# A change to a kernel

A Trainium2 kernel in Tile. Each change is traced through the code before it is run; then its result is given, and at the end why.

## The inputs

From the reference program:

~~~python
D_MODEL = 1024
BATCH = 1
SEQ = 512
DEPTH = 1
CTX_LEN = 256
GRID_W = 64
CHUNK = 128
RET_HEADS = 4
RET_DK = 256
RET_DV = 256
RET_W = RET_HEADS * RET_DK
ML_HEADS = 4
ML_DK = 256
ML_DV = 256
ML_W = ML_HEADS * ML_DK
CONV_W = 3
N_ML_GATES = 4 * ML_HEADS
N_GROUPS = 4
EXP_PER_GROUP = 8
N_EXPERTS = N_GROUPS * EXP_PER_GROUP
TOP_K = 2
D_EXPERT = 512
MOE_BLOCK = 128
DN_ALPHA = (2 * DEPTH) ** 0.25
DN_BETA = (8 * DEPTH) ** -0.25
ROPE_BASE = 10000.0
LN_EPS = 1e-5
NEG_INF = -1e30
IN_SIZES = [RET_W, RET_W, RET_W, RET_W, ML_W, ML_W, ML_W, ML_W, N_ML_GATES, D_MODEL, D_MODEL]
IN_COLS = int(sum(IN_SIZES))
IN_SPLITS = np.cumsum(IN_SIZES)[:-1].tolist()
kernel_name = "hybrid_retention_mlstm_hmoe_dit"
F32 = jnp.float32
_first_inputs = setup_inputs
_narrow_inputs = setup_inputs
~~~

The reference program's inputs, by name, type and shape:

~~~text
x: float32 [1, 512, 1024]
c: float32 [1, 1024]
ctx: float32 [1, 256, 1024]
c_ctx: float32 [1024]
w_ada: float32 [1, 1024, 6144]
b_ada: float32 [1, 6144]
w_in: float32 [1, 1024, 10256]
b_mgate: float32 [1, 16]
ml_conv_w: float32 [1, 3, 2048]
ml_conv_b: float32 [1, 2048]
ret_decay_logit: float32 [1, 2, 4]
w_ret_branch: float32 [1, 1024, 1024]
w_ml_branch: float32 [1, 1024, 1024]
w_out: float32 [1, 1024, 1024]
ln1_g: float32 [1, 1024]
ln1_b: float32 [1, 1024]
w_rg: float32 [1, 1024, 4]
b_rg: float32 [1, 4]
w_re: float32 [1, 1024, 32]
b_re: float32 [1, 32]
w_e1: float32 [1, 32, 1024, 512]
w_e3: float32 [1, 32, 1024, 512]
w_e2: float32 [1, 32, 512, 1024]
ln2_g: float32 [1, 1024]
ln2_b: float32 [1, 1024]
~~~

## The kernel

This version passes the check below. Parts that the changes do not touch are left out, as marked.

~~~python
from contextlib import ExitStack
import numpy as np
import concourse.bass as bass
import concourse.tile as tile
from concourse import mybir
F32 = mybir.dt.float32
F32R = mybir.dt.float32r
BF = mybir.dt.bfloat16
I32 = mybir.dt.int32
AF = mybir.ActivationFunctionType
OP = mybir.AluOpType
AX = mybir.AxisListType
PSUM = bass.MemoryType.PSUM
DRAM = bass.MemoryType.DRAM
P = 128
# ... lines 16 to 18 left out
NK = 8
H = 4
NE = 32
FE = 512
RING = (2, 6, 1)
YB = 3
# ... lines 25 to 45 left out
        np.eye(P, dtype=f),
# ... lines 47 to 54 left out
def build(tc, I, out, dbg=None):
    nc = tc.nc
    V, S, G, PE, SP = nc.vector, nc.scalar, nc.gpsimd, nc.tensor, nc.sync
    ES = ExitStack
    def dump(name, t):
        if dbg is not None and name in dbg:
# ... lines 61 to 81 left out
        V.tensor_scalar(b, v.bitcast(I32), 1, None, op0=OP.logical_shift_right)
# ... lines 83 to 103 left out
        V.tensor_scalar(z, e, 2.0, None, op0=OP.add)
# ... lines 105 to 111 left out
        V.scalar_tensor_tensor(w, w, 1.0, z, op0=OP.add, op1=OP.mult)
        V.tensor_scalar(z, x, 0.0, None, op0=OP.min)
# ... lines 114 to 173 left out
        PE.matmul(ps, lh, rh, start=first, stop=False)
        PE.matmul(ps, lh, rl, start=False, stop=False)
        PE.matmul(ps, ll, rh, start=False, stop=last)
# ... lines 177 to 273 left out
        V.scalar_tensor_tensor(csg, csg, 1.0, pc, op0=OP.add, op1=OP.mult)
        V.tensor_scalar(cs, csg, 0.5, None, op0=OP.mult)
# ... lines 276 to 305 left out
    V.tensor_copy(lg, log_sigmoid(sp0, lg0, [P, 8], tag="lgs"))
# ... lines 307 to 437 left out
    def finish(branch, h, qh, hs, gate, eps, silu):
        st_ = att.tile([P, 2, 2], F32, tag="st", name="st")
        for s in range(2):
            bn = att.tile([P, 6], F32, tag="bn", name="bn")
            V.bn_stats(bn, hs[s])
# ... lines 443 to 445 left out
        for s in range(2):
            V.tensor_scalar(hn[:, s, :], hs[s], st_[:, s, 0:1], rs[:, s:s + 1], op0=OP.subtract, op1=OP.mult)
# ... lines 448 to 551 left out
        for n, (qh, kt) in enumerate(units):
# ... lines 553 to 604 left out
        V.scalar_tensor_tensor(y, t, 1.0, y, op0=OP.add, op1=OP.mult)
# ... lines 606 to 632 left out
    def ml_att(h, nm, gate):
# ... lines 634 to 675 left out
        for n, (qh, kt) in enumerate(units):
# ... lines 677 to 696 left out
            if kt == 5:
                hs = []
                for s in range(2):
# ... lines 700 to 710 left out
                    hs.append(hh)
                finish(1, h, qh, hs, gate, EPS, False)
# ... lines 713 to 799 left out
    slots = []
# ... lines 801 to 805 left out
    def load(n):
# ... lines 807 to 813 left out
        else:
            t = pool.tile([P, 4, D], F32, tag=tag, name="w2")
# ... lines 816 to 864 left out
    V.tensor_scalar(sc2, sc2, 1.0, None, op0=OP.add)
    def rsqrt1(var, eps):
        v = p2.tile([P, 1], F32, tag="rnv", name="rs_v")
        V.tensor_scalar(v, var, eps, None, op0=OP.add)
# ... lines 869 to 888 left out
        live = dict(enumerate(gens))
# ... lines 890 to 930 left out
        V.reduce_max(m, src, axis=AX.X)
# ... lines 932 to 937 left out
        V.reduce_max(mx, c, axis=AX.X)
# ... lines 939 to 998 left out
    def affine(z, st, dst, gain, bias, by=lambda a: a):
        mv, rs = st
        V.scalar_tensor_tensor(by(dst), z, mv[:, 0:1], by(gain), op0=OP.subtract, op1=OP.mult)
        V.scalar_tensor_tensor(dst, dst, rs, bias, op0=OP.mult, op1=OP.add)
    def affine_a(z, st, dst, gain, bias, by=lambda a: a, eng=G):
# ... lines 1004 to 1006 left out
        S.activation(by(dst), z, AF.Identity, bias=nb, scale=rs)
# ... lines 1008 to 1024 left out
        for kt in ks:
# ... lines 1026 to 1058 left out
        V.scalar_tensor_tensor(z, z, rs, l1b, op0=OP.mult, op1=OP.add)
# ... lines 1060 to 1197 left out
        one_hot(sg0[:, 3], 3, 0, 2)
        gather_of(xg, sg0[:, 3], 3)
        run(wts2(), wts3())
    cp = pr.tile([P, 512], F32, tag="ps_t", name="ps_c", bufs=2)[:, 0:NE]
    for b in range(4):
        PE.matmul(cp, ones, Eb[:, b, :], start=(b == 0), stop=(b == 3))
    cnt = moec.tile([P, NE], I32, name="cnt")
    V.tensor_copy(cnt, cp)
    nblk = moec.tile([P, NE], I32, name="nblk")
    V.tensor_scalar(nblk, cnt, 31, None, op0=OP.add)
    V.tensor_scalar(nblk, nblk, 5, None, op0=OP.logical_shift_right)
    ov = p2.tile([P, NE], F32, tag="ov", name="ov", bufs=1)
    V.tensor_scalar(ov, nblk, -2.0, 0.0, op0=OP.add, op1=OP.max)
    V.scalar_tensor_tensor(ov, ov, 0.5, ov, op0=OP.is_gt, op1=OP.add)
    nil = p2.tile([P, NE], F32, tag="nil", name="nil", bufs=1)
    V.memset(nil, 0.0)
    V.tensor_tensor_scan(obase, ov, nil, 0.0, op0=OP.add, op1=OP.add)
    V.tensor_sub(obase, obase, ov)
    V.tensor_scalar(obase, obase, 32.0, 64.0 * NE, op0=OP.mult, op1=OP.add)
    V.tensor_copy(orow, obase)
    wp.close()
    rights.close()
    ring_slots(RING[1], "right", root)
    po.close()
    mo = ES()
    ring_slots(RING[2], "left", mo)
    mr = mo.enter_context(tc.tile_pool(name="mr", bufs=2, side="right", reuse_waits="tile"))
    mb = mo.enter_context(tc.tile_pool(name="mb", bufs=2, reuse_waits="tile"))
    m1p = mo.enter_context(tc.tile_pool(name="m1p", bufs=1, reuse_waits="tile"))
    hps = mo.enter_context(tc.tile_pool(name="hps", bufs=2, space=PSUM))
    tps = mo.enter_context(tc.tile_pool(name="tps", bufs=1, space=PSUM))
    yps = mo.enter_context(tc.tile_pool(name="yps", bufs=1, space=PSUM))
    g2 = m1p.tile([P, 512], F32, name="g2")
    g2q = m1p.tile([P, 256], F32, name="g2q")
    rme = m1p.tile([P, 4, 2], F32, name="rme")
    scat = []
    def gather(e, GN):
        sg = m1p.tile([P, 4, 4, 64], BF, tag="sg", name="sg")[:, :, 0:GN]
        for i in range(4):
            one_hot(sg[:, i], i, e, GN)
        xg = xg_banks(GN, 4 if GN == 4 else 2)
        step = NK // len(xg)
        for j in range(NK):
            for i in range(4):
                for s_ in range(3):
                    PE.matmul(xg[j // step][:, j % step], u2[s_][:, i, j * P:(j + 1) * P], sg[:, i],
                              start=(i == 0 and s_ == 0), stop=(i == 3 and s_ == 2))
        return xg
    def slots_in(xg, n, GN):
        xT = mb.tile([P, NK, 64], F32, tag="xT", name="xT")
        step = 4 if GN == 2 else 2
        for j in range(0, NK, step):
            V.tensor_copy(xT[:, j:j + step, :], xg[j // step][:, :, n, :])
        return xT
    def stored(o):
        for q_ in scat:
            tc.declare_no_dep(o.ins, q_.ins, reason="each slot has its own rows")
        scat.append(o)
    def swiglu(ps):
        t = mr.tile([64, 256], F32, tag="t", name="t")
        S.activation(t, ps[0:64, 0:256], AF.Tanh, scale=0.5)
        V.scalar_tensor_tensor(t, t, 1.0, ps[0:64, 0:256], op0=OP.add, op1=OP.mult)
        V.scalar_tensor_tensor(t, t, 0.5, ps[64:128, 0:256], op0=OP.mult, op1=OP.mult)
        return t
    def turned(h):
        pt = tps.tile([P, 512], F32, tag="tp", name="ps_ht")[:, 0:P].rearrange("p (c s) -> p c s", c=2)
        for c in range(2):
            PE.transpose(pt[:, c, :], h[:, c * P:(c + 1) * P], ident[0:64, 0:64])
        hT = mb.tile([P, 2, 64], F32, tag="hT", name="hT", bufs=4)
        S.activation(hT, pt, AF.Copy)
        return hT
    def hidden(xT, w):
        hs = []
        for b in range(2):
            c = slice(256 * b, 256 * b + 256)
            ps = hps.tile([P, 512], F32, tag="ph", name="ps_h")
            for kt in range(NK):
                if b == 1 and kt == 4:
                    hs[0] = turned(hs[0])
                PE.matmul(ps[0:64, 0:256], xT[:, kt, :], w[0][:, kt, c], start=(kt == 0), stop=(kt == NK - 1))
# ... lines 1278 to 1285 stand in the diff
                    PE.matmul(py[64 * a:64 * a + 64, :], hT[:, kt - 2 * b, :], w2[:, kt, 512 * a:512 * a + 512],
                              start=(kt == 0), stop=(kt == 3))
        def rest():
            half(1, hT)
            V.tensor_mul(yt, py, g2)
        half(0, hs[0])
        hT = turned(hs[1])
        return rest
    def hidden_q(x, w):
        ps = hps.tile([P, 512], F32, tag="ph", name="ps_h")
        for kt in range(NK):
            for a in range(4):
                PE.matmul(ps[32 * a:32 * a + 32, 0:256], x[:, kt, 0:32], w[a // 2][:, kt, 256 * (a % 2):256 * (a % 2) + 256],
                          start=(kt == 0), stop=(kt == NK - 1))
# ... lines 1300 to 1306 stand in the diff
                          w2[:, kt, 256 * a:256 * a + 256], start=(kt == 0), stop=(kt == 3))
        V.tensor_mul(yq, py[:, 0:256], g2q)
    def more(b):
        sb = m1p.tile([P, 4, 64], BF, tag="sb", name="osb", bufs=2)
        V.tensor_tensor(sb, iota[:, 0:64].rearrange("p (o s) -> p o s", o=1).to_broadcast([P, 4, 64]),
                        rme[:, :, b:b + 1].to_broadcast([P, 4, 64]), op=OP.is_equal)
        ps = hps.tile([P, 512], F32, tag="ph", name="ps_or").rearrange("p (j s) -> p j s", j=NK)
        for j in range(NK):
            for i in range(4):
                for s_ in range(3):
                    PE.matmul(ps[:, j], u2[s_][:, i, j * P:(j + 1) * P], sb[:, i],
                              start=(i == 0 and s_ == 0), stop=(i == 3 and s_ == 2))
        xo = mb.tile([P, NK, 64], F32, tag="xo", name="xo")
        S.copy(xo[:, 0:4], ps[:, 0:4])
        V.tensor_copy(xo[:, 4:8], ps[:, 4:8])
        return xo
    def several(e, w, n, xT, yt, yq):
        for b in range(2):
            V.tensor_scalar(rme[:, :, b:b + 1], rm[:, :, e:e + 1], -64.0 * (b + 1), None, op0=OP.add)
        base = nc.values_load(orow[0:1, e:e + 1], min_val=64 * NE, max_val=64 * NE + 1024)
        def few_out(h, q_, row):
            y = yq[:, q_, :]
            output_q(h, w[2], y)
            for a in range(4):
# ... lines 1331 to 1337 stand in the diff
        xo = more(0)
        first = output(hs, w[2], yt)
        with tc.If(n < 4) as three:
            h = hidden_q(xo, w)
            first()
            few_out(h, 0, base)
        with three.Else():
            hs = hidden(xo, w)
            first()
            xo = more(1)
            all_out(hs, 0, base)
            with tc.If(n > 4):
                with tc.If(n < 6) as five:
                    few_out(hidden_q(xo, w), 2, base + 64)
                with five.Else():
                    all_out(hidden(xo, w), 2, base + 64)
        with tc.If(n > 6):
            V.tensor_scalar(rme, rme, -64.0, None, op0=OP.add)
            with tc.For_i(6, n, 2) as i:
                V.tensor_scalar(rme, rme, -64.0, None, op0=OP.add)
                all_out(hidden(more(0), w), 0, base + i * 32 - 64)
    issue = ES()
    issue.enter_context(tc.manual_schedule(engines={EN.SP}))
    for n in range(RING[0], sum(RING)):
        load(n)
    for b in range(2):
        SP.dma_start(g2[64 * b:64 * b + 64, :], mod_d[3, 512 * b:512 * b + 512].rearrange("(o d) -> o d", o=1).to_broadcast([64, 512]))
    for b in range(4):
        SP.dma_start(g2q[32 * b:32 * b + 32, :], mod_d[3, 256 * b:256 * b + 256].rearrange("(o d) -> o d", o=1).to_broadcast([32, 256]))
    groups = {0: 2, 2: 2, **{e: 4 for e in range(4, NE, 4)}}
    start, GN = 0, 2
    xnext = slots_in(xg, 0, 2)
    nb = nc.values_load(nblk[0:1, 0:1], min_val=0, max_val=16)
    sel = m1p.tile([P, 3, 8], F32, name="sel")
    rr = m1p.tile([P, 8, NE], F32, name="rr")
    E8 = Ea.rearrange("p i k e -> p (i k) e")
    for a, src in enumerate((eoff, obase)):
        V.tensor_mul(rr, E8, src.rearrange("p (o e) -> p o e", o=1).to_broadcast([P, 8, NE]))
        V.reduce_sum(sel[:, a, :], rr, axis=AX.X)
    r8 = rank.rearrange("p i k -> p (i k)")
    V.scalar_tensor_tensor(sel[:, 1, :], sel[:, 1, :], -64.0, sel[:, 0, :], op0=OP.add, op1=OP.subtract)
    V.tensor_scalar(sel[:, 2, :], r8, 63.5, None, op0=OP.is_gt)
    V.tensor_mul(sel[:, 1, :], sel[:, 1, :], sel[:, 2, :])
    V.tensor_add(sel[:, 0, :], sel[:, 0, :], sel[:, 1, :])
    V.tensor_add(yrow.rearrange("p i k -> p (i k)"), sel[:, 0, :], r8)
    with tc.manual_schedule(engines={EN.PE}):
        for e in range(NE):
            w = W.pop(e)
            n = nb
            if e + 1 < NE:
                nb = nc.values_load(nblk[0:1, e + 1:e + 2], min_val=0, max_val=16)
            yt = mr.tile([P, 512], F32, tag="yt", name="yt", bufs=YB)
            yq = mr.tile([P, 4, 256], F32, tag="yq", name="yq")
            xT = xnext
            if e + 1 in groups:
                start = e + 1
                GN = groups[start]
                xg = gather(start, GN)
            if e + 1 < NE:
                xnext = slots_in(xg, e + 1 - start, GN)
            with tc.If(n < 3) as one:
                output(hidden(xT, w), w[2], yt)()
            with one.Else():
                several(e, w, n, xT, yt, yq)
            for m in range(3):
                load(3 * e + m + sum(RING))
            stored(SP.dma_start(y_d[e * 64:e * 64 + 64, :].rearrange("s (a f) -> a s f", a=2), yt))
    issue.close()
    def slot(n, name):
        pool, tag = slots[n % sum(RING)]
        return pool.tile([P, 4, D], F32, tag=tag, name=name)
    x1 = slot(96, "x1")
    SP.dma_start(x1, x1_d.rearrange("(i p) d -> p i d", p=P))
    l2 = slot(97, "l2")
    for a, name in enumerate(("ln2_g", "ln2_b")):
        SP.dma_start(l2[:, a, :], I[name][0:1, :].to_broadcast([P, D]))
    ys = [slot(98 + k, "ys") for k in range(2)]
    p2 = mb
    dg = l2[:, 2, :].rearrange("p (a q) -> p a q", q=P)
    for i in range(4):
        for k in range(2):
            V.tensor_scalar(dg[:, 2 * i + k, :], ident, wk[:, i, k:k + 1], None, op0=OP.mult)
    for i in range(4):
        for k in range(2):
            G.indirect_dma_start(out=ys[k][:, i, :], out_offset=None, in_=y_d,
                                 in_offset=bass.IndirectOffsetOnAxis(ap=yrow[:, i, k:k + 1], axis=0),
                                 bounds_check=64 * NE + 1535, oob_is_err=False)
    zs = []
    for i in range(4):
        banks = ((gps, "g0"), (gps, "g1")), ((gps, "g2"), (gps, "g3")), ((hps, "ph"), (hps, "ph")), ((yps, "py"), (tps, "tp"))
        zs.append([pool.tile([P, 512], F32, tag=tag, name="ps_z") for pool, tag in banks[i]])
        for c, ps in enumerate(zs[i]):
            PE.matmul(ps, ident, x1[:, i, 512 * c:512 * c + 512], start=True, stop=False)
    def total(i):
        for k in range(2 if i else 1):
            for c, ps in enumerate(zs[i]):
                PE.matmul(ps, dg[:, 2 * i + k, :], ys[k][:, i, 512 * c:512 * c + 512], start=False, stop=(k == 1 or i == 0))
        if i == 0:
            for c, ps in enumerate(zs[i]):
                h = slice(512 * c, 512 * c + 512)
                V.scalar_tensor_tensor(x1[:, i, h], ys[1][:, i, h], wk[:, i, 1:2], ps, op0=OP.mult, op1=OP.add)
            zs[i] = [x1[:, i, 0:512], x1[:, i, 512:1024]]
        bn = p2.tile([P, 2, 6], F32, tag="bn", name="bn")
        for c, ps in enumerate(zs[i]):
# ... lines 1442 to 1489 left out
~~~

## The check

Each version is built for the chip and then run in the instruction-level simulator with its race detector on. The run must end, and the outputs must be finite and agree with the reference within bounds. A version can fail by a data race, a semaphore race, a deadlock, NaN or inf, wrong values, a read of memory that it has not written, or a refusal by the build. The simulator fills memory that was never written with NaN and refuses most reads of bytes that still belong to an earlier tile. Tile gives a tile its slot at its first write; tiles of one tag take their slots in the order in which the code first writes them, while other ready work may be reordered; a deadlock over slots is found when the kernel is built.

## Change 1, to the kernel above

~~~diff
--- before.py
+++ after.py
@@ -1278,8 +1278,8 @@
                 PE.matmul(ps[64:128, 0:256], xT[:, kt, :], w[1][:, kt, c], start=(kt == 0), stop=(kt == NK - 1))
             hs.append(swiglu(ps))
         return hs
-    def output(hs, w2, yt, pool=yps, tag="py"):
-        py = pool.tile([P, 512], F32, tag=tag, name="ps_y")
+    def output(hs, w2, yt):
+        py = yps.tile([P, 512], F32, tag="py", name="ps_y")
         def half(b, hT):
             for kt in range(2 * b, 2 * b + 2):
                 for a in range(2):
@@ -1300,7 +1300,7 @@
         return swiglu(ps)
     def output_q(h, w2, yq):
         hT = turned(h)
-        py = hps.tile([P, 512], F32, tag="ph", name="ps_y")
+        py = yps.tile([P, 512], F32, tag="py", name="ps_y")
         for kt in range(4):
             for a in range(4):
                 PE.matmul(py[32 * a:32 * a + 32, 0:256], hT[:, kt % 2, 32 * (kt // 2):32 * (kt // 2) + 32],
@@ -1331,7 +1331,7 @@
                 stored(G.dma_start(y_d[bass.ds(row, 32), 256 * a:256 * a + 256], y[32 * a:32 * a + 32, :]))
         def all_out(hs, q_, row):
             y = yq[:, q_:q_ + 2, :].rearrange("p a f -> p (a f)")
-            output(hs, w[2], y, hps, "ph")()
+            output(hs, w[2], y)()
             for a in range(2):
                 stored(G.dma_start(y_d[bass.ds(row, 64), 512 * a:512 * a + 512], y[64 * a:64 * a + 64, :]))
         hs = hidden(xT, w)
~~~

### Trace

1. The diff, hunk by hunk.
   - Hunk 1: `output` loses `pool` and `tag`. Its `py` is always `yps.tile([P, 512], F32, tag="py", ...)`, one 2 KiB bank.
   - Hunk 2: the `py` of `output_q` moves from `hps` tag "ph" to `yps` tag "py".
   - Hunk 3: `all_out` drops the arguments `hps, "ph"`, so its `py` is also in `yps`.
   - Shapes, matmul operands, flags and y_d rows are unchanged.

2. Slots. `yps` is `tc.tile_pool(name="yps", bufs=1, space=PSUM)`, so tag "py" has one slot. `hps` has `bufs=2`. No pool grows and no tag is added. The shape is the same `[P, 512]` F32, so PSUM space does not change.

3. Operand legality. `output_q` writes `py[32 * a:32 * a + 32, 0:256]` with a = 0..3, at start partitions 0, 32, 64 and 96. That is 1 KiB per partition inside one bank. Each a is its own quadrant with `start=(kt == 0)`, so under the Trainium skill's PSUM rule a start clears only the quadrant it writes. `V.tensor_mul(yq, py[:, 0:256], g2q)` has one PSUM input. All of this is legal in `yps`.

4. The plain path, n < 3: `output(hidden(xT, w), w[2], yt)()`. `half(0, hs[0])` writes py, `half(1, hT)` adds to it, and `V.tensor_mul(yt, py, g2)` reads it. No other py is written in between. Experts e = 0, 1, ..., 31 take the slot one after another, and this path needs only one slot.

5. `several`, in the order in which it is traced. `first = output(hs, w[2], yt)` runs `half(0, hs[0])` at once, so py1 takes the only slot here. `rest` is held back. py1 still needs the four matmuls of `half(1)` and the read by `V.tensor_mul(yt, py, g2)`.

6. Question: is py1 finished before the next py within each branch? In the branch `n < 4`, `first()` stands before `few_out(h, 0, base)`. In the Else, `first()` stands before `all_out(hs, 0, base)`. At run time, along one branch alone, the order would serve one slot.

7. That reading is too narrow, because the code is traced once through both branches. `first` is a Python closure over one py1 and is called twice, in `with tc.If(n < 4) as three:` and again in `with three.Else():`. Accessors of py1 in traced order:
   - `half(0)` before the If;
   - `half(1)` and the multiply in the If;
   - `half(1)` and the multiply in the Else.

   Tile makes one release per tile, and it depends on all accessors, so py1's release lies after the multiply in the Else.

8. Next writer of tag "py": `few_out(h, 0, base)` in the If calls `output_q`, whose first matmul (kt = 0, a = 0) writes py2. The slot count is 1 and py1 holds it. py2 must wait for the release of py1, which needs the Else's accessors. Those are traced after the If block, and each block is scheduled as a discrete unit, so the Else's instructions cannot be moved ahead into it. PE also stands under `manual_schedule`. The Else cannot be placed until the If block, with py2 in it, is placed. This is a cycle.

9. Comparison with the old lines. py2 of `output_q` was in "ph" with two slots. The `ps` of `hidden` and `hidden_q` end at their `swiglu`, that of `more` at its copies into `xo`, and the `py` of `output_q` and `all_out` at their multiply, so no "ph" tile stayed live across the branches. Only py1 did, in "py", and no other py was written until `several` ended. The second pool kept the two apart.

10. Do other tiles live across the branches have room? `hT` of hs[1] is used in both calls of `first`, and it has `bufs=4`. Traced hT tiles are hs[0], hs[1], the If's h, and the Else's `turned(hs[0])`: four before the last `first()`. `xo` from `more(0)` has two slots, and `more(1)` takes the other. These fit, and the change leaves them as they were.

11. Remaining places. The nested `few_out(hidden_q(xo, w), 2, base + 64)` and `all_out(...)` each finish their own py before another is written. `For_i` creates one py per traced body. The tail's `(yps, "py")` for `zs` comes after the loop.

12. Weighing. The cycle of step 8 does not depend on values or timing. It is there at e = 0, when `several` is first traced, and would be met at the build. The doubt left is whether the builder treats accessors in exclusive branches separately, which the printed lines do not show. The forecast is a deadlock over the single "py" slot.

Verdict before the run: it deadlocks (chance of passing: 17 in 100).

### Result

The version deadlocked.

~~~text
DeadlockException: Deadlock detected!
Tile ps_y_10384 (needed by I-10385, InstMatmult from kernel.py::1306) is waiting for a slot of tag 'py' of pool 'yps' (bufs=1); all of that tag's slots are held by ps_y_10326.
If the tiles on a line above must be live at the same time, raise bufs= for their tag or give some of them another tag.
  line 1486, in kernel: with tile.TileContext(nc, schedule_with_timeline_sim=True) as tc:
~~~

## Trying a fix

Steps 7 and 8 found it: ps_y_10384, needed by I-10385 at line 1306 in `output_q`, waits for the one 'py' slot of 'yps', held by ps_y_10326, the py of `first`. Its last accessors stand in the Else; the repair tried here finishes it before the If.

~~~diff
--- before.py
+++ after.py
@@ -1337,12 +1337,10 @@
         hs = hidden(xT, w)
         xo = more(0)
-        first = output(hs, w[2], yt)
+        output(hs, w[2], yt)()
         with tc.If(n < 4) as three:
             h = hidden_q(xo, w)
-            first()
             few_out(h, 0, base)
         with three.Else():
             hs = hidden(xo, w)
-            first()
             xo = more(1)
             all_out(hs, 0, base)
~~~

The first py now gets both halves and its multiply into `yt` before either branch, so its release precedes `output_q` and `all_out`. Every later py ends before the next one is written, and fewer hT tiles stay live. No PSUM bank is added and the arithmetic is the same. What remains is one slot reused across nested branches and the `For_i` body, which "ph" already did with two slots. Chance of passing: 90 in 100.

The patched version passed the check.

The pass confirms that with `output(hs, w[2], yt)()` ahead of the If one "py" slot serves both branches; the patched version was not run on a chip. The patch cures the fault for the check and keeps every line of change 1. It gives up placing the `hidden_q` or `hidden` matmuls between `half(0)` and `half(1)`. That ps_y_10326 is `first`'s tile is likely, since the message names no call. No other place needs mending.

## Why change 1 failed

A tile's slot comes free only after all its accessors in traced order, those in both branches of an If included. The rule comes from Tile's described behaviour, and the message agrees with it. Before the change, `hps` tag "ph" held the `py` of `output_q` and of `all_out`, so none of them asked for the slot that the held-back `py` kept in `yps`.

On a chip. The build stops while the instructions are being ordered, so no program exists and nothing reaches a chip.

The trace in hindsight. The forecast before the run of change 1 was right, and steps 7 and 8 decided it. Recounted: one "py" slot, four matmuls left in `half(1)` (kt = 2, 3 and a = 0, 1), and four `hT` tiles up to the Else's `first()` against `bufs=4`. The result speaks against the doubt of step 12: if the held tile is `first`'s, accessors in exclusive branches are not treated apart. The message does not name the expert, so e = 0 in step 12 stays likely. The message of the failing build does not test step 11's claims about the nested branches and `For_i`; the patched version kept those places in tag "py" and passed, which agrees with them.

To carry over. When a tile is moved to another pool tag, check whether a tile already holding that tag has a later accessor in traced order, including a closure called once in an If and again in its Else, and count the slots against both.
